# A change to a kernel

A Trainium2 kernel in raw Bass. Each change is traced through the code before it is run; then its result is given, and at the end why.

## The inputs

From the reference program:

~~~python
D_MODEL = 1024
BATCH = 1
SEQ = 256
DEPTH = 2
CHUNK = 64
N_MEM = 256
D_MIX = D_MODEL
D_GLA = D_MIX // 2
D_SGU = D_MIX - D_GLA
GLA_HEADS = 4
D_QK = D_GLA // 2
GLA_DK = D_QK // GLA_HEADS
GLA_DV = D_GLA // GLA_HEADS
GATE_RANK = 16
GATE_TEMP = 16.0
SGU_GROUPS = 4
SGU_BLOCK = 128
SGU_CH = D_SGU // SGU_GROUPS
XATTN_HEADS = 4
XATTN_DH = D_MODEL // XATTN_HEADS
N_EXPERTS = 16
N_EXPERT_GROUPS = 4
EXPERTS_PER_GROUP = N_EXPERTS // N_EXPERT_GROUPS
TOP_K = 2
D_EXPERT = D_MODEL // 2
DN_ALPHA = (2.0 * DEPTH) ** 0.25
DN_BETA = (8.0 * DEPTH) ** -0.25
LN_EPS = 1e-5
RMS_EPS = 1e-6
D_IN = 2 * D_QK + 2 * D_GLA + GATE_RANK + 2 * D_SGU
DEPTH_2 = 1
F32 = jnp.float32
EPS = 1e-6
PLE_DIM = 256
A_HEADS = 8
A_HEAD_DIM = 64
A_WIDTH = A_HEADS * A_HEAD_DIM
MOBA_BLOCK = 256
MOBA_TOPK = 3
MOBA_QCHUNK = 16
SSD_D_INNER = D_MODEL
SSD_HEAD_DIM = 64
SSD_HEADS = SSD_D_INNER // SSD_HEAD_DIM
SSD_GROUPS = 2
SSD_D_STATE = 128
SSD_CONV = 4
SSD_CHUNK = 256
MOE_GROUPS = 4
OFF_Q = 0
def setup_inputs(seed=0):
    out = dict(first_inputs(seed))
    for name, value in second_inputs(seed + 1).items():
        if name != "x":
            out[name + "_2"] = value
    return out
def setup_inputs(seed=0):
    import zlib
    import numpy as np
    out = dict(_drawn_inputs(seed))
    spreads = {}
    factors = {'d_skip_2': 5.133,
     'ssd_norm_g_2': 3.056,
     'ffn_norm_g_2': 2.682,
     'b_rg_2': 4.382,
     'b_re_2': 8.0,
     'final_norm_g_2': 2.857}
    for name, (base, spread) in spreads.items():
        noise = np.random.default_rng([zlib.crc32(name.encode()), seed]).standard_normal(out[name].shape)
        drawn = base * np.exp(spread * noise) if base else spread * noise
        out[name] = jnp.asarray(drawn.astype(out[name].dtype))
    for name, factor in factors.items():
        out[name] = (out[name] * factor).astype(out[name].dtype)
    return out
~~~

## The kernel

This version passes the check below. Parts that the changes do not touch are left out, as marked.

~~~python
from contextlib import ExitStack
import concourse.bass as bass
from concourse import mybir
F32 = mybir.dt.float32
F32R = mybir.dt.float32r
ACT = mybir.ActivationFunctionType
ALU = mybir.AluOpType
AX = mybir.AxisListType.X
P = 128
CHUNK_COLS = 2048
RAW = 4
UNIT = 1024
# ... lines 13 to 15 left out
class Counter:
    def __init__(self, eng, sem):
        self.eng, self.sem, self.n = eng, sem, 0
    def link(self, ins):
        self.n += 1
        ins.then_inc(self.sem, 1)
        self.eng.wait_ge(self.sem, self.n)
def build(nc, a, out):
    DEPTH, D = a["w_in"].shape[0], a["w_in"].shape[1]
    T = a["x"].shape[1]
    TT = T // P
    KC = D // P
    NE, FF = a["w_gate"].shape[1], a["w_gate"].shape[3]
    FC = FF // P
    DQK = a["w_a2"].shape[2]
    DGLA = a["gla_norm_g"].shape[1]
    RANK = a["w_a2"].shape[1]
    DSGU = a["sgu_ln_g"].shape[1]
    GH = 4
    DK, DV = DQK // GH, DGLA // GH
    LCH = 64
    SG = a["w_s"].shape[1]
    XH = 4
    XD = D // XH
    ALPHA = (2.0 * DEPTH) ** 0.25
    LN_EPS, RMS_EPS = 1e-5, 1e-6
    GATE_TEMP = 16.0
    AH, AD = 8, 64
    SH = a["a_log_2"].shape[1]
    SP = D // SH
    SGR = 2
    CONV = a["conv_w_2"].shape[1]
    CDIM = a["conv_w_2"].shape[2]
    CB = CDIM // P
    XB_BLOCKS = CDIM // 512
    PLE = a["p_2"].shape[3]
    PAIRS = GH // 2
# ... lines 53 to 56 left out
    O_Q2, O_K2, O_V2, O_Z2, O_XB2 = 0, 512, 1024, 1536, 1536 + D
    O_DT2 = O_XB2 + CDIM
    O_GA2 = O_DT2 + SH
    O_GB2 = O_GA2 + D
# ... lines 61 to 73 left out
    def plan_job(*names):
        nonlocal next_slot
# ... lines 76 to 79 left out
    def plan_dense(sources, *names):
        nonlocal n_units, plain
# ... lines 82 to 96 left out
    def plan_routing(L, turned_input):
        nonlocal next_slot
# ... lines 99 to 108 left out
    def plan_moe(gate, up, down):
        nonlocal n_units, plain, next_slot
        moe_at.append((n_units, list(turns)))
        def halves(w):
            c = w.shape[0] // P // 2
# ... lines 114 to 148 left out
    HB = 4
# ... lines 150 to 171 left out
    expert_loads = {at // 2 + k: m for m, (at, _) in enumerate(moe_at) for k in range(UNITS // 2 * NE)}
# ... lines 173 to 183 left out
    with ExitStack() as ctx:
        def sb(name, shape, dt=F32):
            return ctx.enter_context(nc.sbuf_tensor(name, shape, dt))
        def sem(name):
            return ctx.enter_context(nc.semaphore(name))
        raw = sb("raw", [P, RAW, CHUNK_COLS])
        w_high = sb("w_high", [P, SPLIT, UNIT], F32R)
        w_low = sb("w_low", [P, SPLIT, UNIT], F32R)
        act_high = sb("act_high", [P, KC, T], F32R)
        act_low = sb("act_low", [P, KC, T], F32R)
        aux_high = sb("aux_high", [P, KC, T], F32R)
        aux_low = sb("aux_low", [P, KC, T], F32R)
        x = sb("x_res", [P, TT, D])
        W1, W2, W3 = (sb(f"work{i}", [P, 2048]) for i in range(1, 4))
        with ExitStack() as dense_only:
            GA, GB = (dense_only.enter_context(nc.sbuf_tensor(f"gate_{k}", [P, 2048], F32)) for k in "ab")
            XB = dense_only.enter_context(nc.sbuf_tensor("xbc", [P, CB * T], F32))
            W0 = dense_only.enter_context(nc.sbuf_tensor("work0", [P, 2048], F32))
        x_odd = sb("x_odd", [P, KC, QUAD, 2, OWN], F32R)
        out_high, out_low = sb("out_high", [P, D], F32R), sb("out_low", [P, D], F32R)
        turner = sb("turner", [P, 3 * P + 4 * NE], F32R)
        unused = sb("unused", [P, CB * T - 2 * D - 3 * P - 4 * NE])
        picked = [sb(f"picked_{k}", [P, TT, QUAD, 2, OWN], F32R) for k in ("even", "odd")]
        norm_p = sb("norm_params", [P, 2, D])
        ident = sb("ident", [P, P])
        tri = sb("tri", [P, TT, T])
        dist = sb("dist", [P, P + T])
        later = sb("later", [P, P])
        half = sb("half", [P, 2])
        NARROW = DEPTH * RANK + 2 * NE + SH + 4
        nar_high = sb("nar_high", [P, KC, NARROW], F32R)
        nar_low = sb("nar_low", [P, KC, NARROW], F32R)
        colc = sb("colc", [P, (CONV + 1) * CB + DEPTH * SG])
        bias = sb("bias", [P, 16 + 20 + 3 * SH])
        st = sb("stats", [P, 812])
# ... lines 219 to 224 stand in the diff
        high_ready, low_ready, unit_used = sem("high_ready"), sem("low_ready"), sem("unit_used")
        filled = [sem(f"filled{i}") for i in range(SLOTS)]
        free = [sem(f"free{i}") for i in range(SLOTS)]
        names = """ident_ready x_loaded small_loaded narrow_loaded norm_loaded mixp_loaded mem_loaded rows_loaded p_loaded
            consts_ready narrow_high narrow_ready act_chain dve_chain pool_chain turned_high normed
# ... lines 230 to 236 stand in the diff
         gate_silu, hid_ready, hid_turned, hid_high, hid_low, y_added) = (
            [sem(f"{n}{m}") for m in range(DEPTH + 1)] for n in
            """picks_made gates_high turner_ready x_filled x_packed gu_copied hidden_filled silu_done hidden_done
            hidden_high hidden_low slots_filled spread_copied gates_copied y_high_done y_low_done sums_done sum_copied
            gate_silu hid_ready hid_turned hid_high hid_low y_added""".split())
        def slot_ps(name):
            s = job[name][0]
            return ps[:, 2 * s:2 * s + 2, :].rearrange("p b n -> p (b n)")
        def slot_banks(name):
            s = job[name][0]
            return ps[:, 2 * s:2 * s + 2, :]
        def wait_full(eng, name):
            slot, turn = job[name]
            eng.wait_ge(filled[slot], turn + 1)
        def wait_released(eng, name):
            slot, turn = job[name]
            eng.wait_ge(free[slot], turn + 1)
        def frees(ins, name):
            ins.then_inc(free[job[name][0]], 1)
        def wait_unit_used(eng, n):
# ... lines 257 to 273 left out
        def wait_lent(eng, n):
            m = expert_loads[n]
            if raw_slot[n] == RAW + 1:
                eng.wait_ge(S["residual_ready"], m + 1)
# ... lines 278 to 291 left out
        rows_raw = W2[0:colc.shape[1], 0:P]
        conv_w = [colc[:, k * CB:(k + 1) * CB] for k in range(CONV)]
        conv_b = colc[:, CONV * CB:(CONV + 1) * CB]
        b_s = [colc[:, (CONV + 1) * CB + l * SG:(CONV + 1) * CB + (l + 1) * SG] for l in range(DEPTH)]
# ... lines 296 to 307 left out
        wsT = GB[:, 512:1024].rearrange("p (g t) -> p g t", g=SG)
        ws_raw = GB[:, 1024:1536].rearrange("p (g t) -> p g t", g=SG)
# ... lines 310 to 325 left out
        twice = W2[:, 2 * FF + 2 * FC * OWN:2 * FF + 2 * FC * OWN + OWN]
        x_even = [v[:].rearrange("p c t -> p (c t)").rearrange("p (c e h s) -> p c e h s", c=KC // 2, e=QUAD, h=2) for v in (act_high, act_low)]
        def own_rows(e, c):
            e4 = e % QUAD
            if e // QUAD % 2:
                return x_odd[:, c, e4, :, :].rearrange("p h s -> p (h s)")
            return x_even[c // (KC // 2)][:, c % (KC // 2), e4, :, :].rearrange("p h s -> p (h s)")
        def own_group(q, g):
            if q % 2:
                return x_odd[:, 2 * g:2 * g + 2, :, :, :]
            c = 2 * g % (KC // 2)
            return x_even[2 * g // (KC // 2)][:, c:c + 2, :, :, :]
        x_tok = [v[:].rearrange("p c t -> p (c t)").rearrange("p (t n) -> p t n", t=TT) for v in (aux_high, aux_low)]
        gates = st[:, 512:512 + TT * NE].rearrange("p (t n) -> p t n", t=TT)
        def stat(at, *shape):
            n = 1
            for k in shape:
                n *= k
            flat = st[:, at:at + n]
            if len(shape) == 1:
# ... lines 346 to 351 stand in the diff
        v_bn, v_mv, v_rstd = stat(64, TT, SG, 6), stat(112, TT, SG, 2), stat(128, TT, SG, 1)
        neg_max, p_sum, p_inv = stat(136, TT, XH), stat(144, TT, XH), stat(152, TT, XH)
        logits = stat(160, TT, NE + 4)
        rank, beat, top = stat(200, TT, 4, 4), stat(232, TT, 4, 4), stat(264, TT, 4, 4)
        r_max, r_sum, r_inv = stat(296, TT, 1), stat(298, TT, 1), stat(300, TT, 1)
        g_score, g_max, g_eq = stat(304, TT, 4), stat(312, TT, 1), stat(316, TT, 4)
        g_seen, g_first = stat(324, TT, 4), stat(332, TT, 4)
        probs = stat(340, TT, NE)
        g_prob, e_max, e_pick, m_sel = stat(372, TT, 4), stat(380, TT, 4), stat(388, TT, 4), stat(396, TT, 1)
        dt_in, dt_soft, dt = stat(400, TT, SH), stat(432, TT, SH), stat(464, TT, SH)
        da, cs = stat(544, TT, SH), stat(576, TT, SH)
        neg_max2, p_sum2, p_inv2 = stat(608, TT, 2), stat(612, TT, 2), stat(616, TT, 2)
        u_ms, u_rs = stat(620, TT, SGR), stat(624, TT, SGR)
        pick, at_place, slot_at = stat(672, TT, NE), stat(704, TT, NE), stat(768, TT, NE)
        slot_gate, most = stat(806, 2), stat(810, 1)
        crowded = stat(811, 1).bitcast(mybir.dt.int32)
        h_tok = W0[:].rearrange("p (t n) -> p t n", t=TT)
        q2T = W1[:, 0:1024].rearrange("p (f t) -> p f t", f=4)
        k2T = W1[:, 1024:2048].rearrange("p (f t) -> p f t", f=4)
        v2 = W2[:, 0:1024].rearrange("p (t n) -> p t n", t=TT)
# ... lines 372 to 382 left out
        cbT = XB[:, 0:768].rearrange("p (g n) -> p g n", g=SGR)
# ... lines 384 to 397 left out
        def _(sp):
            sp.dma_start(x[:], a["x"][0].rearrange("(t p) n -> p t n", p=P)).then_inc(S["x_loaded"], 16)
            for n, src in enumerate(stream):
# ... lines 401 to 404 left out
                dst = raw_tile(n).rearrange("p (c n) -> p c n", c=src.shape[1])
                sp.dma_start(dst, src).then_inc(loaded[raw_slot[n]], 16)
            for t in range(TT):
                sp.wait_ge(S["normed"], TT * (len(norms) - 1) + t + 1)
                sp.dma_start(out[0, t * P:t * P + P, :], sig[:, t, :]).then_inc(S["stored"], 16)
            sp.wait_ge(S["stored"], 16 * TT)
        @block.gpsimd
        def _(pool):
            chain = Counter(pool, S["pool_chain"])
            chain.link(nc.gpsimd.memset(ident[:], 0.0))
            nc.gpsimd.affine_select(ident[:], ident[:], [[-1, P]], ALU.not_equal, 1.0, base=0, channel_multiplier=1).then_inc(S["ident_ready"], 1)
            with nc.allow_non_contiguous_dma(reason="narrow weight columns, loaded once"):
                c0 = 0
                for w, k0, k in ([(a["w_in"][l], O_A, RANK) for l in range(DEPTH)]
                                 + [(a["w_router"], 0, NE), (a["w_in_2"][0], O_DT2, SH),
                                    (a["w_re_2"][0], 0, NE), (a["w_rg_2"][0], 0, 4)]):
                    src = w.rearrange("(c p) n -> p c n", p=P)[:, :, k0:k0 + k]
                    pool.dma_start(nar_raw[:, :, c0:c0 + k], src).then_inc(S["narrow_loaded"], 16)
                    c0 += k
            def load_small():
                nconv = CONV * CB
                pool.dma_start(rows_raw[0:nconv], a["conv_w_2"][0].rearrange("k (b p) -> (k b) p", p=P)).then_inc(S["rows_loaded"], 16)
                pool.dma_start(rows_raw[nconv:nconv + CB], a["conv_b_2"][0].rearrange("(b p) -> b p", p=P)).then_inc(S["rows_loaded"], 16)
                pool.dma_start(rows_raw[nconv + CB:nconv + CB + DEPTH * SG], a["b_s"].rearrange("l g p -> (l g) p")).then_inc(S["rows_loaded"], 16)
                for dst, vec in ((b_router, a["b_router"]), (b_re[:, 0:NE], a["b_re_2"][0]), (b_re[:, NE:NE + 4], a["b_rg_2"][0]),
                               (dt_bias, a["dt_bias_2"][0]), (neg_a, a["a_log_2"][0]), (d_skip, a["d_skip_2"][0])):
                    pool.dma_start(dst, bcast(vec, vec.shape[0])).then_inc(S["small_loaded"], 16)
            def load_mix_params(l):
                for dst, vec in ((gn_g, a["gla_norm_g"]), (sln_g, a["sgu_ln_g"]), (sln_b, a["sgu_ln_b"])):
                    pool.dma_start(dst, bcast(vec[l], 512)).then_inc(S["mixp_loaded"], 16)
# ... lines 435 to 440 stand in the diff
                g, b = norms[k]
                pool.dma_start(norm_p[:, 0, :], bcast(g, D)).then_inc(S["norm_loaded"], 16)
                if b is not None:
                    pool.dma_start(norm_p[:, 1, :], bcast(b, D)).then_inc(S["norm_loaded"], 16)
            def load_layer(l):
                pool.dma_start(mem_tok, a["mem"][0].rearrange("(t p) n -> p t n", p=P)).then_inc(S["mem_loaded"], 16)
                load_mix_params(l)
            load_layer(0)
            load_small()
            chain.link(nc.gpsimd.memset(tri[:], 1.0))
            for t in range(TT):
                chain.link(nc.gpsimd.affine_select(tri[:, t, :], tri[:, t, :], [[1, T]], ALU.is_ge, 0.0, base=-P * t, channel_multiplier=-1))
            for t in range(TT):
                at = dist[:, 0:P] if t == 0 else dist[:, P:P + T]
                chain.link(nc.gpsimd.iota(at, [[1, P * (t + 1)]], base=-P * t, channel_multiplier=-1, allow_small_or_imprecise_dtypes=True))
                chain.link(nc.gpsimd.affine_select(at, at, [[-1, P * (t + 1)]], ALU.is_ge, NEG, base=P * t, channel_multiplier=1))
            chain.link(nc.gpsimd.memset(later[:], 1.0))
            chain.link(nc.gpsimd.affine_select(later[:], later[:], [[-1, P]], ALU.is_gt, 0.0, base=0, channel_multiplier=1))
            chain.link(nc.gpsimd.memset(later[LCH:P, 0:LCH], 0.0))
            chain.link(nc.gpsimd.memset(half[:], 0.0))
# ... lines 461 to 480 stand in the diff
            def begin(name):
                slot, turn = job[name]
                if turn:
                    pe.wait_ge(free[slot], turn)
            def full(ins, name):
                ins.then_inc(filled[job[name][0]], 1)
            def three(out, hl_l, hl_r, first, last):
                (lh, ll), (rh, rl) = hl_l, hl_r
                pe.matmul(out, lh, rh, start=first, stop=False)
                pe.matmul(out, lh, rl, start=False, stop=False)
                return pe.matmul(out, ll, rh, start=False, stop=last)
            def unit_ready(n):
                pe.wait_ge(low_ready, n + 1)
            def weights(n, lo, hi):
                return w_high[:, n % SPLIT, lo:hi], w_low[:, n % SPLIT, lo:hi]
            def operand(pair, c, lo, hi):
                return pair[0][:, c, lo:hi], pair[1][:, c, lo:hi]
            MAIN, AUX = (act_high, act_low), (aux_high, aux_low)
            def dense_cols(name, src=MAIN):
                nonlocal n
# ... lines 501 to 513 left out
            def dense_rows(names, chunks, src=MAIN):
                nonlocal n
# ... lines 516 to 529 left out
            def dense_turned(name, src=MAIN):
                nonlocal n
# ... lines 532 to 576 left out
            def experts(m):
                nonlocal n
                pe.wait_ge(S["routed"], m + 1)
# ... lines 580 to 589 left out
            def experts_all(m):
                n0, at = moe_at[m]
                G, U, TS, Y0 = (ps[:, 2 * s:2 * s + 2, :] for s in (G_SLOT, U_SLOT, T_SLOT, Y0_SLOT))
                residual(m, start=False, stop=True)
                for s in range(SLOTS):
                    pe.wait_ge(free[s], at[s])
# ... lines 596 to 630 left out
            def experts_own(m):
                n0, at = moe_at[m]
# ... lines 633 to 673 left out
                def add(e):
# ... lines 675 to 683 left out
                for s in range(SLOTS):
                    pe.wait_ge(free[s], at[s])
                pe.wait_ge(S["tok_low"], m + 1)
# ... lines 687 to 692 left out
                for e in range(NE + 2):
# ... lines 694 to 698 left out
                    if e >= 2:
                        add(e - 2)
# ... lines 701 to 722 left out
            def sums_started(m):
                pe.wait_ge(S["residual_ready"], m + 1)
# ... lines 725 to 727 left out
            def places(name, m):
                begin(name)
                pe.wait_ge(S["picks_ready"], m + 1)
# ... lines 731 to 742 left out
            for l in range(DEPTH):
# ... lines 744 to 747 left out
                if l == 0:
                    begin("colc")
                    pe.wait_ge(S["rows_loaded"], 48)
                    rows_n = colc.shape[1]
# ... lines 752 to 765 left out
                for g in range(SG):
# ... lines 767 to 785 left out
                for k in range(PAIRS):
                    begin(L + f"kv{k}")
                    for c in range(NCH):
                        t, hf = c // 2, c % 2
                        rows = slice(LCH * hf, LCH * hf + LCH)
                        i = pe.matmul(slot_banks(L + f"kv{k}")[:, hf, 256 * t:256 * t + 256], k_dec[rows, t, k * P:k * P + P],
                                      v_gla[rows, t, k * 2 * DV:(k + 1) * 2 * DV], start=True, stop=True)
# ... lines 793 to 797 left out
                for t in range(TT):
                    for g in range(SG):
# ... lines 800 to 858 left out
            def scores(k):
                begin(f"2.s{k}")
                for t in range(TT):
                    for par in range(2):
                        rows = slice(AD * par, AD * par + AD)
                        at = slice(0, P) if t == 0 else slice(P, P + T)
                        i = pe.matmul(slot_banks(f"2.s{k}")[:, par, at], q2T[rows, k, t * P:t * P + P], k2T[rows, k, 0:P * (t + 1)], start=True, stop=True)
# ... lines 866 to 892 left out
            def sources():
# ... lines 894 to 900 left out
                for g in range(SGR):
                    dst = slot_banks("2.cb")[:, g, :]
                    bT, cT = xbcT[:, D // P + g, :], xbcT[:, D // P + SGR + g, :]
# ... lines 904 to 906 left out
                for t in range(TT):
                    begin(f"2.xs{t}")
                    for b in range(D // P):
# ... lines 910 to 983 left out
        def _(act):
            chain = Counter(act, S["act_chain"])
            n = 0
            A = nc.scalar.activation
            def split(count):
                nonlocal n
                for _ in range(count):
                    if n < N_UNITS:
                        c = n // 2
                        act.wait_ge(loaded[raw_slot[c]], 16 * raw_turn[c])
                        if n >= SPLIT:
                            wait_unit_used(act, n - SPLIT)
                        A(split_unit(n)[0], raw_unit(n), ACT.Copy).then_inc(high_ready, 1)
                    n += 1
# ... lines 998 to 1012 left out
            def experts(m):
                nonlocal n
                act.wait_ge(S["routed"], m + 1)
# ... lines 1016 to 1088 left out
            def tokens_high(src):
                A(x_tok[0], src, ACT.Copy).then_inc(S["tok_high"], 1)
            split(SPLIT)
            for l in range(DEPTH):
# ... lines 1093 to 1103 left out
                chain.link(A(soft, slot_ps(L + "z")[:, 0:TT * DQK].rearrange("p (t n) -> p t n", t=TT), ACT.Abs))
                chain.link(A(soft, soft, ACT.Exp, scale=-1.0))
# ... lines 1106 to 1114 left out
                frees(A(qT_gla, slot_ps(L + "qT")[:, 0:PAIRS * T].rearrange("p (a t) -> p a t", a=PAIRS), ACT.Copy,
                        scale=float(DK) ** -0.5), L + "qT")
# ... lines 1117 to 1141 left out
                for t in range(TT):
                    act.wait_ge(S["smax_ready"], TT * l + t + 1)
                    for h in range(XH):
                        i = A(prob[:, t, h, :], slot_ps(L + f"s{t}")[:, h * T:h * T + T], ACT.Exp, bias=neg_max[:, t, h:h + 1],
                              scale=float(XD) ** -0.5, accum_out=p_sum[:, t, h:h + 1])
# ... lines 1147 to 1166 left out
            def exponentials(k):
                act.wait_ge(S["smax_ready"], TT * DEPTH + k + 1)
                pk = p2[k % 2]
                for t, at in enumerate((slice(0, P), slice(P, P + T))):
                    for par in range(2):
                        i = A(pk[:, par, at], pk[:, par, at], ACT.Exp, bias=neg_max2[:, t, par:par + 1], accum_out=p_sum2[:, t, par:par + 1])
# ... lines 1173 to 1184 left out
            columns_turned("q", q2T, float(AD) ** -0.5)
# ... lines 1186 to 1190 left out
            chain.link(A(dt_soft, dt_in, ACT.Abs))
            chain.link(A(dt_soft, dt_soft, ACT.Exp, scale=-1.0))
# ... lines 1193 to 1221 left out
            for t in range(TT):
                act.wait_ge(S["u_ready"], t + 1)
                for g in range(SGR):
                    i = A(usq[:, t, g * 512:g * 512 + 512], zs[:, t, g * 512:g * 512 + 512], ACT.Square, accum_out=u_ms[:, t, g:g + 1])
# ... lines 1226 to 1230 left out
            tiles_high(act_high, ("2.x1T0", "2.x1T1"))
            tokens_high(h_tok)
            narrow_copied("2.router", NE + 4)
            act.wait_ge(S["router_max"], DEPTH + 1)
            A(g_prob, g_prob, ACT.Exp).then_inc(S["router_exp"], 1)
            act.wait_ge(S["arg_ready"], 1)
            A(probs, probs, ACT.Exp).then_inc(S["arg_exp"], 1)
            experts(DEPTH)
            turned_high(aux_high, ("2.pT",), PLE // P)
            split(2)
            for t in range(TT):
                read_out(f"2.pp{t}", pp[:, t, :].rearrange("p (b n) -> p b n", b=2))
            tiles_high(act_high, ("2.x2T0", "2.x2T1"))
            split(8)
            for t in range(TT):
                read_out(f"2.pg{t}", sig[:, t, :].rearrange("p (b n) -> p b n", b=2), ACT.Sigmoid)
        @block.vector
        def _(dve):
            V = nc.vector
            chain = Counter(dve, S["dve_chain"])
# ... lines 1251 to 1256 stand in the diff
                    if n < N_UNITS:
                        dve.wait_ge(high_ready, n + 1)
                        V.tensor_tensor(split_unit(n)[1], raw_unit(n), split_unit(n)[0].bitcast(F32), ALU.subtract).then_inc(low_ready, 1)
                    n += 1
            def turned_low(low, high, names, width=4):
                nonlocal turned
                for k, name in enumerate(names):
                    turned += 1
                    dve.wait_ge(S["turned_high"], turned)
                    src = slot_ps(name)[:, 0:width * T].rearrange("p (c t) -> p c t", t=T)
                    frees(V.tensor_tensor(low[:, width * k:width * k + width, :], src,
                                          high[:, width * k:width * k + width, :].bitcast(F32), ALU.subtract), name)
            def tiles_low(low, high, names):
                nonlocal turned
                for t, name in enumerate(names):
                    turned += 1
                    dve.wait_ge(S["turned_high"], turned)
# ... lines 1274 to 1290 stand in the diff
                        dve.wait_ge(arrived, t + 1)
                    for b in range(2):
                        i = V.bn_stats(bn[:, t, b, :], src[:, t, 512 * b:512 * b + 512])
                link(i)
# ... lines 1295 to 1313 stand in the diff
            def add_branch(names, dst, scale):
                for t, name in enumerate(names):
                    wait_full(dve, name)
                    i = V.scalar_tensor_tensor(dst[:, t, :], x[:, t, :], scale, slot_ps(name), ALU.mult, ALU.add)
                    frees(i, name)
                    wait_released(dve, name)
            def ranks(v):
                link(V.tensor_tensor(rank[:, :, :, 1:4], v[:, :, :, 0:1].to_broadcast([P, TT, 4, 3]), v[:, :, :, 1:4], ALU.is_ge))
                link(V.tensor_tensor(rank[:, :, :, 0:1], v[:, :, :, 1:2], v[:, :, :, 0:1], ALU.is_gt))
                for j in range(1, 4):
                    if j > 1:
                        link(V.tensor_tensor(beat[:, :, :, 0:j], v[:, :, :, j:j + 1].to_broadcast([P, TT, 4, j]), v[:, :, :, 0:j], ALU.is_gt))
                        link(V.tensor_tensor(rank[:, :, :, 0:j], rank[:, :, :, 0:j], beat[:, :, :, 0:j], ALU.add))
                    if j < 3:
                        link(V.tensor_tensor(beat[:, :, :, j + 1:4], v[:, :, :, j:j + 1].to_broadcast([P, TT, 4, 3 - j]), v[:, :, :, j + 1:4], ALU.is_ge))
                        link(V.tensor_tensor(rank[:, :, :, j + 1:4], rank[:, :, :, j + 1:4], beat[:, :, :, j + 1:4], ALU.add))
            def first_best(score):
                link(V.tensor_reduce(g_max, score, AX, ALU.max))
                link(V.tensor_tensor(g_eq, score, g_max.to_broadcast([P, TT, 4]), ALU.is_ge))
                for g in range(1, 4):
                    link(V.tensor_tensor(g_seen[:, :, g:g + 1], g_seen[:, :, g - 1:g], g_eq[:, :, g - 1:g], ALU.max))
                link(V.tensor_tensor(g_first, g_eq, g_seen, ALU.is_gt))
            def normalised(weight):
                link(V.tensor_reduce(r_sum, weight, AX, ALU.add))
# ... lines 1338 to 1341 left out
            def route_one(l):
# ... lines 1343 to 1345 left out
                frees(V.tensor_tensor(logits[:, :, 0:NE], src, b_router.unsqueeze(1).to_broadcast([P, TT, NE]), ALU.add), name)
# ... lines 1347 to 1354 left out
                link(V.tensor_reduce(g_score, top, AX, ALU.add))
# ... lines 1356 to 1360 left out
                V.tensor_tensor(groups(pick), groups(pick), over_e(g_first), ALU.mult).then_inc(S["picks_ready"], 1)
                dve.wait_ge(S["picks_ready"], l + 1)
            def route_two():
# ... lines 1364 to 1366 left out
                frees(V.tensor_tensor(logits, src, b_re.unsqueeze(1).to_broadcast([P, TT, NE + 4]), ALU.add), name)
# ... lines 1368 to 1378 left out
                V.tensor_copy(pick, flat(top)).then_inc(S["picks_ready"], 1)
                link(V.tensor_reduce(e_max, ev, AX, ALU.max))
                link(V.tensor_tensor(e_pick, e_max, g_first, ALU.mult))
                link(V.tensor_reduce(m_sel, e_pick, AX, ALU.add))
                link(V.tensor_tensor(probs, logits[:, :, 0:NE], m_sel.to_broadcast([P, TT, NE]), ALU.subtract))
                V.tensor_tensor(probs, probs, flat(top), ALU.mult).then_inc(S["arg_ready"], 1)
                dve.wait_ge(S["arg_exp"], 1)
# ... lines 1386 to 1389 left out
            def place(m):
# ... lines 1391 to 1396 left out
                V.tensor_scalar(crowded, most, float(OWN), None, ALU.is_gt)
                link(V.tensor_scalar(slot_at, at_place, -1.0, None, ALU.add))
                V.tensor_copy(most, most).then_inc(S["routed"], 1)
            def tokens_low(src, scale, m):
                dve.wait_ge(S["tok_high"], m + 1)
                V.tensor_tensor(x_tok[1], src, x_tok[0].bitcast(F32), ALU.subtract).then_inc(S["tok_low"], 1)
                V.tensor_scalar(y_acc, x[:], scale, None, ALU.mult).then_inc(S["residual_ready"], 1)
                dve.wait_ge(S["residual_ready"], m + 1)
            def experts(m):
                nonlocal n
                dve.wait_ge(S["routed"], m + 1)
# ... lines 1408 to 1415 left out
            def experts_all(m):
# ... lines 1417 to 1419 left out
                for e in range(NE):
# ... lines 1421 to 1430 left out
                    for t, y in enumerate((Y0, TS)):
                        V.tensor_tensor(y_acc[:, t, :], y_acc[:, t, :], flat2(y), ALU.add).then_inc(y_added[m], 1)
# ... lines 1433 to 1435 left out
            def experts_own(m):
# ... lines 1437 to 1455 left out
                def slot_gates(e):
                    dve.wait_ge(spread_copied[m], e + 1)
                    both = spread[:, e % 2, P:P + 2 * NE].bitcast(F32).rearrange("p (h n) -> p n h", h=2)[:, e, :]
                    V.tensor_reduce(slot_gate[:, e % 2:e % 2 + 1], both, AX, ALU.add).then_inc(gates_copied[m], 1)
                choose(0)
                V.tensor_tensor(twice, ident[:, 0:OWN], ident[:, OWN:P], ALU.add)
# ... lines 1462 to 1484 left out
            for l in range(DEPTH):
# ... lines 1486 to 1493 left out
                if l == 0:
# ... lines 1495 to 1497 left out
                    frees(V.tensor_copy(colc[:], slot_ps("colc")[:, 0:colc.shape[1]]), "colc")
                    wait_released(dve, "colc")
                wait_full(dve, L + "z")
                z = slot_ps(L + "z")[:, 0:TT * DQK].rearrange("p (t n) -> p t n", t=TT)
                dve.wait_ge(S["soft_ready"], l + 1)
                frees(V.scalar_tensor_tensor(log_a, z, 0.0, soft, ALU.min, ALU.subtract), L + "z")
                tiles_low(aux_low, aux_high, (L + "memT0", L + "memT1"))
                split(4)
                wait_full(dve, L + "wsT")
                link(V.tensor_copy(wsT, slot_ps(L + "wsT")[:, 0:SG * P].rearrange("p (g t) -> p g t", g=SG)))
                frees(V.memset(wsT[LCH:P, :, 0:LCH], 0.0), L + "wsT")
                wait_released(dve, L + "decay")
                V.tensor_tensor(k_dec, qk[:, :, DQK:2 * DQK], soft, ALU.mult).then_inc(S["kdec_ready"], 1)
                split(4)
                wait_released(dve, L + "vs")
                for t in range(TT):
                    for g in range(SG):
                        i = V.bn_stats(v_bn[:, t, g, :], gelu_v[:, t, g * P:g * P + P])
                link(i)
                for t in range(TT):
# ... lines 1518 to 1531 stand in the diff
                        i = V.scalar_tensor_tensor(gelu_v[:, t, at], gelu_v[:, t, at], v_rstd[:, t, g, :], sln_b[:, at], ALU.mult, ALU.add)
                i.then_inc(S["vnorm_ready"], 1)
                for k in range(PAIRS):
                    wait_full(dve, L + f"kv{k}")
                    for c in range(NCH):
                        t, hf = c // 2, c % 2
                        for par in range(2):
                            rows = slice(DK * par, DK * par + DK)
                            kv = slot_banks(L + f"kv{k}")[rows, hf, 2 * DV * t + DV * par:2 * DV * t + DV * par + DV]
                            if c == 0:
                                i = V.tensor_copy(state[rows, k, c, :], kv)
                            else:
                                i = V.scalar_tensor_tensor(state[rows, k, c, :], state[rows, k, c - 1, :], chunk_decay[rows, k, c:c + 1],
                                                           kv, ALU.mult, ALU.add)
                        if c < NCH - 1:
                            link(i)
                    frees(i, L + f"kv{k}")
                split(4)
                wait_full(dve, L + "mix_sgu")
                wait_released(dve, L + "u")
                for t in range(TT):
                    for g in range(SG):
                        at = slice(g * P, g * P + P)
                        i = V.scalar_tensor_tensor(ymix[:, t, DGLA + g * P:DGLA + g * P + P], slot_banks(L + "mix_sgu")[:, t, at],
                                                   b_s[l][:, g:g + 1], gelu_u[:, t, at], ALU.add, ALU.mult)
                frees(i, L + "mix_sgu")
# ... lines 1558 to 1565 stand in the diff
                            at = slice((2 * k + par) * DV, (2 * k + par + 1) * DV)
                            i = V.scalar_tensor_tensor(ymix[:, t, at], slot_banks(L + f"o{t}")[:, par, k * P:k * P + P],
                                                       o_rs[:, t, PAIRS * par + k:PAIRS * par + k + 1], gn_g[:, at], ALU.mult, ALU.mult)
                    frees(i, L + f"o{t}")
                split(4)
                wait_released(dve, L + "o1")
                wait_released(dve, L + "r")
                for t in range(TT):
                    V.tensor_tensor(ymix[:, t, 0:DGLA], ymix[:, t, 0:DGLA], silu_r[:, t, :], ALU.mult).then_inc(S["ymix_ready"], 1)
                tiles_low(act_low, act_high, (L + "yT0", L + "yT1"))
                split(8)
                add_branch((L + "h0", L + "h1"), summed, ALPHA)
                layer_norm(3 * l, summed, 2)
                split(6)
                tiles_low(act_low, act_high, (L + "x1T0", L + "x1T1"))
                split(16)
                for t in range(TT):
                    wait_full(dve, L + f"s{t}")
                    link(V.tensor_reduce(neg_max[:, t, :], slot_ps(L + f"s{t}").rearrange("p (h m) -> p h m", h=XH), AX, ALU.max))
                    V.tensor_scalar(neg_max[:, t, :], neg_max[:, t, :], -(float(XD) ** -0.5), None, ALU.mult).then_inc(S["smax_ready"], 1)
# ... lines 1586 to 1608 left out
            def convolved(b):
                for ab in "ab":
                    wait_released(dve, f"2.xb{b}{ab}")
                for k in range(CONV):
                    for f in range(4):
# ... lines 1614 to 1617 left out
                        else:
                            i = V.scalar_tensor_tensor(xbcT[:, c, :], src, conv_w[k][:, c:c + 1], xbcT[:, c, :], ALU.mult, ALU.add)
# ... lines 1620 to 1622 left out
            def biased(k):
                pk = p2[k % 2]
                wait_full(dve, f"2.s{k}")
                for par in range(2):
                    slope = 2.0 ** (-8.0 * (2 * k + par + 1) / AH)
                    i = V.scalar_tensor_tensor(pk[:, par, :], dist[:], slope, slot_banks(f"2.s{k}")[:, par, 0:P + T], ALU.mult, ALU.add)
# ... lines 1629 to 1652 left out
            def decay_weights(k):
                dve.wait_ge(S["e_ready"], k + 1)
                g = HB * k // (SH // SGR)
                V.tensor_tensor(decay2, decay2, cbT[:, g, :].unsqueeze(1).to_broadcast([P, HB, T + P]), ALU.mult).then_inc(S["m_ready"], 1)
            def scan_added(k):
                wait_full(dve, f"2.y{k}")
                at = slice(HB * SP * k, HB * SP * (k + 1))
                frees(V.tensor_tensor(xs[:, :, at], xs[:, :, at], slot_banks(f"2.y{k}")[:, :, 0:HB * SP], ALU.add), f"2.y{k}")
            split(4)
            wait_full(dve, "2.dt")
            frees(V.tensor_tensor(dt_in, slot_ps("2.dt")[:, 0:TT * SH].rearrange("p (t n) -> p t n", t=TT),
                                  dt_bias.unsqueeze(1).to_broadcast([P, TT, SH]), ALU.add), "2.dt")
# ... lines 1665 to 1667 left out
            link(V.scalar_tensor_tensor(dt, dt_in, 0.0, dt_soft, ALU.max, ALU.add))
# ... lines 1669 to 1694 left out
            for g in range(SGR):
# ... lines 1696 to 1698 left out
            wait_released(dve, "2.cb")
            split(4)
            decay_logs(0)
            for k in range(3):
                split(2)
                decay_weights(k)
                split(2)
                scan_added(k)
                decay_logs(k + 1)
            split(2)
            decay_weights(3)
            split(2)
            scan_added(3)
            wait_released(dve, f"2.y{SH // HB - 1}")
            wait_released(dve, "2.z1")
            for t in range(TT):
                V.tensor_tensor(zs[:, t, :], zs[:, t, :], xs[:, t, :], ALU.mult).then_inc(S["u_ready"], 1)
            for t in range(TT):
                wait_full(dve, f"2.ya{t}")
                if t == 0:
# ... lines 1719 to 1726 stand in the diff
                    at = slice(g * 512, g * 512 + 512)
                    i = V.scalar_tensor_tensor(zs[:, t, at], zs[:, t, at], u_rs[:, t, g:g + 1], norm_p[:, 0, at], ALU.mult, ALU.mult)
                i.then_inc(S["normed"], 1)
            tiles_low(aux_low, aux_high, ("2.uT0", "2.uT1"))
            split(6)
            for t in range(TT):
                wait_full(dve, f"2.yb{t}")
                if t == 0:
                    wait_released(dve, "2.gb1")
                frees(V.tensor_tensor(gb[:, t, :], gb[:, t, :], slot_ps(f"2.yb{t}"), ALU.mult), f"2.yb{t}")
            wait_released(dve, "2.yb1")
            for t in range(TT):
                V.tensor_tensor(ga[:, t, :], ga[:, t, :], gb[:, t, :], ALU.add).then_inc(S["m2_ready"], 1)
            split(2)
            tiles_low(act_low, act_high, ("2.mT0", "2.mT1"))
            split(6)
            add_branch(("2.h0", "2.h1"), x, 1.0)
            rms_norm(3 * DEPTH + 2, x, h_tok, W2[:].rearrange("p (t n) -> p t n", t=TT))
            tiles_low(act_low, act_high, ("2.x1T0", "2.x1T1"))
            tokens_low(h_tok, 1.0, DEPTH)
# ... lines 1747 to 1762 left out
            link(V.tensor_tensor(x[:], x[:], sig, ALU.add))
            rms_norm(3 * DEPTH + 3, x, sig, pp)
def kernel(**inputs):
# ... lines 1766 to 1770 left out
    for name, value in inputs.items():
        value = np.ascontiguousarray(value)
        arrays[f"in_{name}"] = value
        args[name] = nc.dram_tensor(f"in_{name}", value.shape, mybir.dt.from_np(value.dtype), kind="ExternalInput").ap()
    shape = inputs["x"].shape
    out = nc.dram_tensor("out", shape, F32, kind="ExternalOutput").ap()
    build(nc, args, out)
    return run_bass_kernel_spmd(nc, [arrays], core_ids=[0]).results[0]["out"]
~~~

## The check

Each version is built for the chip and then run in the instruction-level simulator with its race detector on. The run must end, and the outputs must be finite and agree with the reference within bounds. A version can fail by a data race, a semaphore race, a deadlock, NaN or inf, wrong values, a read of memory that it has not written, or a refusal by the build. The simulator fills memory that was never written with NaN and refuses most reads of bytes that still belong to an earlier tile.

## Change 1, to the kernel above

~~~diff
--- before.py
+++ after.py
@@ -219,6 +219,7 @@
         hT = sb("hT", [P, FC, P], F32R)
         spread = sb("spread", [P, 2, 2 * P + 2 * NE], F32R)
         slot_no = sb("slot_no", [P, OWN])
+        exponent = sb("exponent", [P, 8])
         csT = W2[0:SH, HB * 384:HB * 384 + T]
         ps = ctx.enter_context(nc.psum_tensor("ps", [P, 2 * SLOTS, 512], F32))
         loaded = [sem(f"loaded{i}") for i in range(RAW + 2)]
@@ -230,7 +231,7 @@
             soft_ready kdec_ready osq_ready vnorm_ready ymix_ready
             smax_ready exp_ready p_ready router_max router_exp moe_added
             conv_done xbc_ready dt_soft dt_ready e_ready m_ready u_ready usq_ready m2_ready
-            arg_ready arg_exp stored picks_ready routed tok_high tok_low residual_ready""".split()
+            arg_ready arg_exp var_ready rstd_ready stored picks_ready routed tok_high tok_low residual_ready""".split()
         S = {n: sem(n) for n in names}
         (picks_made, gates_high, turner_ready, x_filled, x_packed, gu_copied, hidden_filled, silu_done, hidden_done,
          hidden_high, hidden_low, slots_filled, spread_copied, gates_copied, y_high_done, y_low_done, sums_done, sum_copied,
@@ -346,6 +347,12 @@
                 return flat
             dims = " ".join("abcd"[:len(shape)])
             return flat.rearrange(f"p ({dims}) -> p {dims}", **dict(zip("abcd", shape)))
+        def minus_half(*shape):
+            n = 1
+            for k in shape:
+                n *= k
+            dims = " ".join("abc"[:len(shape)])
+            return exponent[:, 0:n].rearrange(f"p ({dims}) -> p {dims}", **dict(zip("abc", shape)))
         bn, mean_var, rstd = stat(0, TT, 2, 6), stat(24, TT, 2), stat(28, TT, 1)
         chunk_decay = stat(32, PAIRS, NCH)
         o_ms, o_rs = stat(40, TT, GH), stat(48, TT, GH)
@@ -435,6 +442,12 @@
                 pool.dma_start(w_a2[0:RANK], a["w_a2"][l]).then_inc(S["mixp_loaded"], 16)
                 pool.dma_start(w_a2[RANK:RANK + 1], a["b_a"][l].rearrange("(a n) -> a n", a=1)).then_inc(S["mixp_loaded"], 16)
                 pool.dma_start(ws_raw, a["w_s"][l].rearrange("g t s -> t g s")).then_inc(S["mixp_loaded"], 16)
+            roots = 0
+            def root(v):
+                nonlocal roots
+                roots += 1
+                pool.wait_ge(S["var_ready"], roots)
+                nc.gpsimd.tensor_tensor(v, v, minus_half(*v.shape[1:]), ALU.pow).then_inc(S["rstd_ready"], 1)
             def load_norm(k):
                 if k:
                     pool.wait_ge(S["normed"], TT * k)
@@ -461,20 +474,27 @@
             chain.link(nc.gpsimd.memset(half[0:LCH, 0:1], 1.0))
             chain.link(nc.gpsimd.memset(half[LCH:P, 1:2], 1.0))
             chain.link(nc.gpsimd.iota(slot_no[:], [[1, OWN]], base=0, channel_multiplier=0, allow_small_or_imprecise_dtypes=True))
+            chain.link(nc.gpsimd.memset(exponent[:], -0.5))
             nc.gpsimd.memset(st[:], 0.0).then_inc(S["consts_ready"], 1)
             load_norm(0)
             for l in range(DEPTH):
                 if l:
                     pool.wait_ge(S["normed"], TT * 3 * l)
                     load_layer(l)
-                load_norm(3 * l + 1)
-                load_norm(3 * l + 2)
-                load_norm(3 * l + 3)
+                root(v_rstd)
+                root(o_rs)
+                for k in range(3):
+                    root(rstd)
+                    load_norm(3 * l + k + 1)
+            root(rstd)
             load_norm(3 * DEPTH + 1)
+            root(u_rs)
             load_norm(3 * DEPTH + 2)
-            load_norm(3 * DEPTH + 3)
             pool.wait_ge(S["m2_ready"], TT)
             pool.dma_start(p_tok, a["p_2"][0, 0].rearrange("(t p) n -> p t n", p=P)).then_inc(S["p_loaded"], 16)
+            root(rstd)
+            load_norm(3 * DEPTH + 3)
+            root(rstd)
         @block.tensor
         def _(pe):
             n = 0
@@ -1251,6 +1271,7 @@
             link = chain.link
             n = 0
             turned = 0
+            roots = 0
             def split(count):
                 nonlocal n
                 for _ in range(count):
@@ -1274,17 +1295,12 @@
                     at = slice(t * P, t * P + P)
                     frees(V.tensor_tensor(low[:, :, at], slot_ps(name).rearrange("p (c s) -> p c s", s=P),
                                           high[:, :, at].bitcast(F32), ALU.subtract), name)
-            def rsqrt(at, count):
-                v = st[:, at:at + count]
-                y, h, q = (st[:, 640 + 8 * k:640 + 8 * k + count] for k in range(3))
-                yi = y.bitcast(mybir.dt.int32)
-                link(V.tensor_scalar(yi, v.bitcast(mybir.dt.int32), 1, None, ALU.logical_shift_right))
-                link(V.tensor_scalar(yi, yi, -1.0, float(0x5F3759DF), ALU.mult, ALU.add))
-                link(V.tensor_scalar(h, v, -0.5, None, ALU.mult))
-                for k in range(3):
-                    link(V.tensor_tensor(q, y, y, ALU.mult))
-                    link(V.tensor_tensor(q, q, h, ALU.mult))
-                    link(V.scalar_tensor_tensor(v if k == 2 else y, q, 1.5, y, ALU.add, ALU.mult))
+            def root_inverted(ins):
+                nonlocal roots
+                roots += 1
+                ins.then_inc(S["var_ready"], 1)
+            def root_ready():
+                dve.wait_ge(S["rstd_ready"], roots)
             def layer_norm(k, src, splits=0, arrived=None):
                 for t in range(TT):
                     if arrived is not None:
@@ -1295,19 +1311,19 @@
                 for t in range(TT):
                     i = V.bn_aggr(mean_var[:, t, :], bn[:, t, :, :])
                 link(i)
-                link(V.tensor_scalar(rstd, mean_var[:, :, 1:2], LN_EPS, None, ALU.add))
-                rsqrt(28, TT)
+                root_inverted(V.tensor_scalar(rstd, mean_var[:, :, 1:2], LN_EPS, None, ALU.add))
                 split(splits)
                 dve.wait_ge(S["norm_loaded"], norm_need[k])
                 for t in range(TT):
                     link(V.scalar_tensor_tensor(src[:, t, :], src[:, t, :], mean_var[:, t, 0:1], norm_p[:, 0, :], ALU.subtract, ALU.mult))
+                    root_ready()
                     V.scalar_tensor_tensor(x[:, t, :], src[:, t, :], rstd[:, t, :], norm_p[:, 1, :], ALU.mult, ALU.add).then_inc(S["normed"], 1)
             def rms_norm(k, src, dst, scratch):
                 for t in range(TT):
-                    i = V.scalar_tensor_tensor(scratch[:, t, :], src[:, t, :], 1.0, src[:, t, :], ALU.mult, ALU.mult, accum_out=rstd[:, t, :])
+                    i = V.scalar_tensor_tensor(scratch[:, t, :], src[:, t, :], 1.0 / D, src[:, t, :], ALU.mult, ALU.mult, accum_out=rstd[:, t, :])
                 link(i)
-                link(V.tensor_scalar(rstd, rstd, 1.0 / D, RMS_EPS, ALU.mult, ALU.add))
-                rsqrt(28, TT)
+                root_inverted(V.tensor_scalar(rstd, rstd, RMS_EPS, None, ALU.add))
+                root_ready()
                 dve.wait_ge(S["norm_loaded"], norm_need[k])
                 for t in range(TT):
                     V.scalar_tensor_tensor(dst[:, t, :], src[:, t, :], rstd[:, t, :], norm_p[:, 0, :], ALU.mult, ALU.mult).then_inc(S["normed"], 1)
@@ -1518,14 +1534,14 @@
                     for g in range(SG):
                         i = V.bn_aggr(v_mv[:, t, g, :], v_bn[:, t, g, :])
                 link(i)
-                link(V.tensor_scalar(v_rstd, v_mv[:, :, :, 1:2], LN_EPS, None, ALU.add))
-                rsqrt(128, TT * SG)
+                root_inverted(V.tensor_scalar(v_rstd, v_mv[:, :, :, 1:2], LN_EPS, None, ALU.add))
                 dve.wait_ge(S["mixp_loaded"], 96 * (l + 1))
                 for t in range(TT):
                     for g in range(SG):
                         at = slice(g * P, g * P + P)
                         i = V.scalar_tensor_tensor(gelu_v[:, t, at], gelu_v[:, t, at], v_mv[:, t, g, 0:1], sln_g[:, at], ALU.subtract, ALU.mult)
                 link(i)
+                root_ready()
                 for t in range(TT):
                     for g in range(SG):
                         at = slice(g * P, g * P + P)
@@ -1558,8 +1574,8 @@
                 for t in range(TT):
                     dve.wait_ge(S["osq_ready"], TT * l + t + 1)
                     link(V.tensor_reduce(o_ms[:, t, :], osq[:, t].rearrange("p b (a n) -> p b a n", a=PAIRS), AX, ALU.add))
-                link(V.tensor_scalar(o_rs, o_ms, 1.0 / DV, RMS_EPS, ALU.mult, ALU.add))
-                rsqrt(48, TT * GH)
+                root_inverted(V.tensor_scalar(o_rs, o_ms, 1.0 / DV, RMS_EPS, ALU.mult, ALU.add))
+                root_ready()
                 for t in range(TT):
                     for par in range(2):
                         for k in range(PAIRS):
@@ -1719,8 +1735,8 @@
                     wait_released(dve, "2.ga1")
                 frees(V.tensor_tensor(ga[:, t, :], ga[:, t, :], slot_ps(f"2.ya{t}"), ALU.mult), f"2.ya{t}")
             dve.wait_ge(S["usq_ready"], 1)
-            link(V.tensor_scalar(u_rs, u_ms, float(SGR) / D, RMS_EPS, ALU.mult, ALU.add))
-            rsqrt(624, TT * SGR)
+            root_inverted(V.tensor_scalar(u_rs, u_ms, float(SGR) / D, RMS_EPS, ALU.mult, ALU.add))
+            root_ready()
             dve.wait_ge(S["norm_loaded"], norm_need[3 * DEPTH + 1])
             for t in range(TT):
                 for g in range(SGR):
~~~

### Trace

**Step 1. Hunks in order.**
- Adds `exponent` [P, 8] F32, 32 bytes per partition.
- Adds the semaphores `var_ready` and `rstd_ready`.
- Adds `minus_half(*shape)`, a view of `exponent`.
- Adds `root(v)` on gpsimd: wait on `var_ready`, in-place `pow`, increment of `rstd_ready`.
- Adds the memset of `exponent`, and reorders `load_norm` calls, the roots and the `p_tok` load.
- Vector: adds a `roots` counter; removes `rsqrt` with its links and its scratch at `st[640..]`.
- `layer_norm` and `rms_norm`: the variance op increments `var_ready`; `root_ready` guards reads of `rstd`; 1/D moves into the squared product.
- The `v_rstd`, `o_rs` and `u_rs` sites get the same treatment.

**Step 2. Space.** The printed tensors can be added with TT=2, KC=8, CB=12, OWN=64 (from `ident[:, 0:OWN]` plus `ident[:, OWN:P]`) and QUAD=4. The region from `gate_a` to `work0` and its overlay are both 36864 bytes. Everything except `w_high` and `w_low` comes to 161816 bytes, and those two add 8192·SPLIT. SPLIT is left out. SPLIT=6 gives 210968, and 211000 with `exponent`, against about 212992 usable (208 KiB). SPLIT=7 would already have failed before the change. The 32 bytes fit at any SPLIT that fitted before.

**Step 3. Shapes and operands of the pow.** `rstd` is [P,2,1], so `minus_half(2,1)` views 2 columns. `v_rstd` is [P,2,4,1] and views 8 columns as "a b c". `o_rs` is [P,2,4] with 8 columns, and `u_rs` is [P,2,2] with 4. None exceeds 8. Both operands are SBUF fp32, so the rule that GpSimd cannot touch PSUM is respected. Whether gpsimd's `tensor_tensor` takes `ALU.pow` the Trainium skill does not say. This stays a small build risk.

**Step 4. Who writes `exponent` before the first root?** `chain.link(nc.gpsimd.memset(exponent[:], -0.5))` increments `pool_chain` and gpsimd waits for it. Every later root follows that wait, so the value is -0.5 and ordered.

**Step 5. `memset(st)` against the roots.** `nc.gpsimd.memset(st[:], 0.0)` increments `consts_ready`, and gpsimd does not wait for it. Can a root touch `st` before it lands? The root waits on `var_ready`, set by a Vector op on the same bytes of `st`. Vector's own first writes to `st` must follow `consts_ready`; its wait is in a left-out line. If that wait is present, the order reaches the root transitively. The core split adds nothing, since each root reads and writes the same partitions.

**Step 6. Matching the order of roots.** Vector in layer l runs `v_rstd`, then `o_rs`, then norms 3l, 3l+1 and 3l+2. Gpsimd runs `root(v_rstd)`, `root(o_rs)`, then three `root(rstd)`. Layer 0 uses counts 1..5 and layer 1 uses 6..10. Afterwards Vector has norm 6 (its call is in left-out lines), `u_rs`, norm 8 and norm 9: counts 11, 12, 13, 14. Gpsimd has `root(rstd)`, `root(u_rs)`, `root(rstd)`, `root(rstd)`. Each count meets the right tensor.

**Step 7. Deadlock by hand.** First trip: gpsimd issues the layer-0 loads, constants and `load_norm(0)`, then waits `var_ready` 1. Vector reaches it with nothing further from gpsimd. `mixp_loaded` 96 is already issued. Norm 0: `var_ready` 3, root, `normed` 2, then `load_norm(1)` waits `normed` 2.
Middle trip: `load_norm(3)` waits 6, then `load_layer(1)` waits 6, then root 6. Vector in layer 1 needs that load and gets it before its root.
End: `load_norm(6)` waits 12. Root 11 lets norm 6 reach 14, and `load_norm(7)` waits 14. Root 12 lets the grouped norm reach 16, and `load_norm(8)` waits 16. `m2_ready` 2 comes from Vector before norm 8. Root 13 brings 18, `load_norm(9)` waits 18, and root 14 ends. In `rms_norm`, `root_ready()` stands before the `norm_loaded` wait, but the parameters for that norm were issued before its root. No cycle forms.

**Step 8. Can a semaphore be met by the wrong increments?** At most one root is outstanding: each site executes `root_ready()` before the next `root_inverted`. `var_ready` has one incrementing engine and `rstd_ready` one. Each wait names exactly the current count, so no ambiguity exists.

**Step 9. Vector accesses around the unlinked variance op.** In `layer_norm` the op writes `rstd`; `split` touches only unit buffers; the first `scalar_tensor_tensor` reads `mean_var` and `src`, linked before. `rstd` is first read after `root_ready()`. At `t` = 1 the wait is already met. For `v_rstd` the subtract-multiply is linked, then `root_ready()` precedes the reading loop. For `o_rs` each reduction is linked, and `u_rs` follows `usq_ready`. In `rms_norm`, `link(i)` covers both accumulator writes before the in-place add. The Trainium skill warns that a same-engine read after write needs a semaphore; each new read has one.

**Step 10. Waits removed with `rsqrt`.** Did its links order anything else? A `rstd_ready` wait implies completion of the Vector variance op and of earlier ops on that in-order engine, so the barrier remains. In the `ya` path, `ga` writes are re-read only after `wait_released(dve, "2.yb1")`. Columns 640..663 of `st` have no printed reader other than `rsqrt`.

**Step 11. Numbers.** `scalar_tensor_tensor` with 1.0/D accumulates x²/D, so adding `RMS_EPS` gives the same quantity. `o_rs` and `u_rs` keep their scales. The bases are variances plus a positive epsilon, so pow(-0.5) is finite and more exact than the bit trick.

**Step 12. The earlier `p_tok` load.** Before, `load_norm(9)` waited for `normed` 18 ahead of it. Now only `normed` 16 and `m2_ready` 2 precede it, so it may run beside `add_branch` and norm 8, which write `x`, `W2` and `h_tok` (`W0`). Does `p_tok` lie there? Its definition is left out. `p_tok` has 512 columns. Unless PE turns it before the experts, it must survive them, and they overlay `W0` with `picked` and GA/GB with `x_odd`, and use `W2` up to at least column 1600 of 2048. The 576 columns of `unused`, in the tail of `XB`, would hold it, and no printed line between m2 and norm 8 touches that range. The wait on `m2_ready` was redundant before and looks like the buffer's true condition. The suspicion is not fully closed by a printed line.

**Step 13. Weighing.** Counts, order and progress agree, and no printed access is unordered. The riskiest new access is Vector reading `rstd` after gpsimd's in-place `pow`, closed by `dve.wait_ge(S["rstd_ready"], roots)`. The residue is a possible race on `p_tok`'s unseen location and a build refusal of the pow. The forecast is a pass.

Verdict before the run: it passes the check (chance of passing: 84 in 100).

### Result

The version passed the check. It also gave the right result on a Trainium2 chip.

## Why change 1 passed

A near version produced NaN or inf:

~~~text
NonfiniteError: stats has 21 nonfinite elements, 16.40625%
~~~

From that version to this one:

~~~diff
--- before.py
+++ after.py
@@ -220,5 +220,5 @@
         spread = sb("spread", [P, 2, 2 * P + 2 * NE], F32R)
         slot_no = sb("slot_no", [P, OWN])
-        minus_half = sb("minus_half", [P, 8])
+        exponent = sb("exponent", [P, 8])
         csT = W2[0:SH, HB * 384:HB * 384 + T]
         ps = ctx.enter_context(nc.psum_tensor("ps", [P, 2 * SLOTS, 512], F32))
@@ -348,4 +348,10 @@
             dims = " ".join("abcd"[:len(shape)])
             return flat.rearrange(f"p ({dims}) -> p {dims}", **dict(zip("abcd", shape)))
+        def minus_half(*shape):
+            n = 1
+            for k in shape:
+                n *= k
+            dims = " ".join("abc"[:len(shape)])
+            return exponent[:, 0:n].rearrange(f"p ({dims}) -> p {dims}", **dict(zip("abc", shape)))
         bn, mean_var, rstd = stat(0, TT, 2, 6), stat(24, TT, 2), stat(28, TT, 1)
         chunk_decay = stat(32, PAIRS, NCH)
@@ -438,9 +444,9 @@
                 pool.dma_start(ws_raw, a["w_s"][l].rearrange("g t s -> t g s")).then_inc(S["mixp_loaded"], 16)
             roots = 0
-            def root(dst, var, eps):
+            def root(v):
                 nonlocal roots
                 roots += 1
                 pool.wait_ge(S["var_ready"], roots)
-                nc.gpsimd.tensor_tensor(dst, var, var, ALU.pow).then_inc(S["rstd_ready"], 1)
+                nc.gpsimd.tensor_tensor(v, v, minus_half(*v.shape[1:]), ALU.pow).then_inc(S["rstd_ready"], 1)
             def load_norm(k):
                 if k:
@@ -469,4 +475,5 @@
             chain.link(nc.gpsimd.memset(half[LCH:P, 1:2], 1.0))
             chain.link(nc.gpsimd.iota(slot_no[:], [[1, OWN]], base=0, channel_multiplier=0, allow_small_or_imprecise_dtypes=True))
+            chain.link(nc.gpsimd.memset(exponent[:], -0.5))
             nc.gpsimd.memset(st[:], 0.0).then_inc(S["consts_ready"], 1)
             load_norm(0)
@@ -475,18 +482,18 @@
                     pool.wait_ge(S["normed"], TT * 3 * l)
                     load_layer(l)
-                root(v_rstd, v_mv[:, :, :, 1:2], LN_EPS)
-                root(o_rs, o_rs, RMS_EPS)
+                root(v_rstd)
+                root(o_rs)
                 for k in range(3):
-                    root(rstd, mean_var[:, :, 1:2], LN_EPS)
+                    root(rstd)
                     load_norm(3 * l + k + 1)
-            root(rstd, rstd, RMS_EPS)
+            root(rstd)
             load_norm(3 * DEPTH + 1)
-            root(u_rs, u_rs, RMS_EPS)
+            root(u_rs)
             load_norm(3 * DEPTH + 2)
             pool.wait_ge(S["m2_ready"], TT)
             pool.dma_start(p_tok, a["p_2"][0, 0].rearrange("(t p) n -> p t n", p=P)).then_inc(S["p_loaded"], 16)
-            root(rstd, rstd, RMS_EPS)
+            root(rstd)
             load_norm(3 * DEPTH + 3)
-            root(rstd, rstd, RMS_EPS)
+            root(rstd)
         @block.tensor
         def _(pe):
@@ -1304,6 +1311,6 @@
                 for t in range(TT):
                     i = V.bn_aggr(mean_var[:, t, :], bn[:, t, :, :])
-                root_inverted(i)
-                dve.wait_ge(S["var_ready"], roots)
+                link(i)
+                root_inverted(V.tensor_scalar(rstd, mean_var[:, :, 1:2], LN_EPS, None, ALU.add))
                 split(splits)
                 dve.wait_ge(S["norm_loaded"], norm_need[k])
@@ -1315,5 +1322,6 @@
                 for t in range(TT):
                     i = V.scalar_tensor_tensor(scratch[:, t, :], src[:, t, :], 1.0 / D, src[:, t, :], ALU.mult, ALU.mult, accum_out=rstd[:, t, :])
-                root_inverted(i)
+                link(i)
+                root_inverted(V.tensor_scalar(rstd, rstd, RMS_EPS, None, ALU.add))
                 root_ready()
                 dve.wait_ge(S["norm_loaded"], norm_need[k])
@@ -1526,6 +1534,6 @@
                     for g in range(SG):
                         i = V.bn_aggr(v_mv[:, t, g, :], v_bn[:, t, g, :])
-                root_inverted(i)
-                dve.wait_ge(S["var_ready"], roots)
+                link(i)
+                root_inverted(V.tensor_scalar(v_rstd, v_mv[:, :, :, 1:2], LN_EPS, None, ALU.add))
                 dve.wait_ge(S["mixp_loaded"], 96 * (l + 1))
                 for t in range(TT):
@@ -1567,5 +1575,5 @@
                     dve.wait_ge(S["osq_ready"], TT * l + t + 1)
                     link(V.tensor_reduce(o_ms[:, t, :], osq[:, t].rearrange("p b (a n) -> p b a n", a=PAIRS), AX, ALU.add))
-                root_inverted(V.tensor_scalar(o_rs, o_ms, 1.0 / DV, None, ALU.mult))
+                root_inverted(V.tensor_scalar(o_rs, o_ms, 1.0 / DV, RMS_EPS, ALU.mult, ALU.add))
                 root_ready()
                 for t in range(TT):
@@ -1728,5 +1736,5 @@
                 frees(V.tensor_tensor(ga[:, t, :], ga[:, t, :], slot_ps(f"2.ya{t}"), ALU.mult), f"2.ya{t}")
             dve.wait_ge(S["usq_ready"], 1)
-            root_inverted(V.tensor_scalar(u_rs, u_ms, float(SGR) / D, None, ALU.mult))
+            root_inverted(V.tensor_scalar(u_rs, u_ms, float(SGR) / D, RMS_EPS, ALU.mult, ALU.add))
             root_ready()
             dve.wait_ge(S["norm_loaded"], norm_need[3 * DEPTH + 1])
~~~

The riskiest place is the operand of the new `pow` together with the handshake around it. `root(v)` computes v to the power -0.5 in place, and needs three things:

- `v` already holds variance plus epsilon. Each site signals `var_ready` from that very write.
- The exponent is written. `chain.link(nc.gpsimd.memset(exponent[:], -0.5))` waits before any root.
- Vector reads only after `dve.wait_ge(S["rstd_ready"], roots)`.

Both engines meet the 14 roots in the same order.

The near version kept the handshake but issued `nc.gpsimd.tensor_tensor(dst, var, var, ALU.pow)`. It raised the variance to itself, never used its `eps`, and never filled or read its `minus_half` tensor. The result is no inverse root. A variance above 1 is amplified instead of normalised, and from about 27 the power leaves fp32 (27 to the 27th is about 4.4e38). The message says 21 elements at 16.40625%, which is 21 of 128, one column of `stats`. That fits overflow on some partitions after amplification. Which norm met it first is not named, so the overflow path is likely. The deciding rule is arithmetic in the code: an inverse root needs exponent -0.5.

The trace in hindsight. Steps 4 and 11 decided it: the exponent is memset to -0.5 and waited for, and the base is a variance plus a positive epsilon. Steps 6 to 8 closed the handshake. The space sum, the 14 roots and the `normed` values recount correctly. The result settles that `pow` on gpsimd builds and gives right values, the doubt of step 3. It also settles that the earlier `p_tok` load of step 12 raised no race in the simulator. That step rested on a left-out definition and a guess at `unused`; step 5 rested on an unseen `consts_ready` wait.

To carry over. When a root moves to another engine as a `pow`, check that the exponent operand is the intended constant, written and waited for before the first use, and that epsilon is already in the base, besides matching the order and counts of the handshake.
